# A change to a kernel

A Trainium2 kernel in Tile for eight cores. Each change is traced through the code before it is run; then its result is given, and at the end why.

## The inputs

From the reference program:

~~~python
D_MODEL = 2048
BATCH = 1
SEQ = 256
DEPTH = 1
CHUNK = 64
Q_BLOCK = 128
MIX_WIDTH = D_MODEL
ATTN_WIDTH = MIX_WIDTH // 2
RET_WIDTH = MIX_WIDTH - ATTN_WIDTH
ATTN_HEADS = 8
HEAD_DIM = ATTN_WIDTH // ATTN_HEADS
KV_HEADS = 2
KV_WIDTH = KV_HEADS * HEAD_DIM
IDX_HEADS = 16
IDX_DIM = 64
TOPK_MAX = 256
RET_HEADS = 8
RET_DK = RET_WIDTH // RET_HEADS
RET_DV = RET_WIDTH // RET_HEADS
ROT_BASE = 10000.0
N_GROUPS = 4
EXPERTS_PER_GROUP = 8
N_EXPERTS = N_GROUPS * EXPERTS_PER_GROUP
TOP_EXPERTS = 2
EXPERT_FF = D_MODEL // 4
EPS = 1e-6
IN_SPLITS = (ATTN_WIDTH, KV_WIDTH, KV_WIDTH,
             IDX_HEADS * IDX_DIM, IDX_DIM, IDX_HEADS,
             RET_WIDTH, RET_WIDTH, RET_WIDTH, RET_WIDTH)
IN_WIDTH = sum(IN_SPLITS)
kernel_name = "hybrid_dsa_retention_hmoe"
_drawn_inputs = setup_float32
def setup_float32(seed: int = 0) -> dict:
    key = jax.random.key(0)
    ks = jax.random.split(key, 16)
    f32 = jnp.float32
    def nrm(k, shape, fan_in):
        return jax.random.normal(k, shape, f32) * (fan_in ** -0.5)
    def gain(k, shape):
        return 1.0 + 0.01 * jax.random.normal(k, shape, f32)
    return {
        "x": jax.random.normal(ks[0], (BATCH, SEQ, D_MODEL), f32),
        "norm1_g": gain(ks[1], (DEPTH, D_MODEL)),
        "w_in": nrm(ks[2], (DEPTH, D_MODEL, IN_WIDTH), D_MODEL),
        "q_norm_g": gain(ks[3], (DEPTH, HEAD_DIM)),
        "k_norm_g": gain(ks[4], (DEPTH, HEAD_DIM)),
        "idx_k_ln_w": gain(ks[5], (DEPTH, IDX_DIM)),
        "idx_k_ln_b": 0.01 * jax.random.normal(ks[6], (DEPTH, IDX_DIM), f32),
        "ret_norm_g": gain(ks[7], (DEPTH, RET_WIDTH)),
        "w_out": nrm(ks[8], (DEPTH, MIX_WIDTH, D_MODEL), MIX_WIDTH),
        "norm2_g": gain(ks[9], (DEPTH, D_MODEL)),
        "w_group": nrm(ks[10], (DEPTH, D_MODEL, N_GROUPS), D_MODEL),
        "w_router": nrm(ks[11], (DEPTH, N_GROUPS, D_MODEL, EXPERTS_PER_GROUP), D_MODEL),
        "w1": nrm(ks[12], (DEPTH, N_EXPERTS, D_MODEL, EXPERT_FF), D_MODEL),
        "w3": nrm(ks[13], (DEPTH, N_EXPERTS, D_MODEL, EXPERT_FF), D_MODEL),
        "w2": nrm(ks[14], (DEPTH, N_EXPERTS, EXPERT_FF, D_MODEL), EXPERT_FF),
    }
def setup_float32(seed=0):
    import zlib
    import numpy as np
    out = dict(_drawn_inputs(seed))
    spreads = {}
    factors = {'q_norm_g': 5.297,
     'k_norm_g': 6.074,
     'idx_k_ln_b': 4.309,
     'ret_norm_g': 4.447,
     'norm2_g': 3.047}
    for name, (base, spread) in spreads.items():
        noise = np.random.default_rng([zlib.crc32(name.encode()), seed]).standard_normal(out[name].shape)
        drawn = base * np.exp(spread * noise) if base else spread * noise
        out[name] = __import__('jax').numpy.asarray(drawn.astype(out[name].dtype))
    for name, factor in factors.items():
        out[name] = (out[name] * factor).astype(out[name].dtype)
    return out
def setup_inputs():
    return {k: jnp.asarray(v).astype(jnp.bfloat16) for k, v in setup_float32(0).items()}
~~~

## The kernel

This version passes the check below.

~~~python
import ml_dtypes
import numpy as np
import concourse.bass as bass
from concourse import mybir
F32 = mybir.dt.float32
BF16 = mybir.dt.bfloat16
A = mybir.AluOpType
AF = mybir.ActivationFunctionType
AX = mybir.AxisListType
BF16_NP = ml_dtypes.bfloat16
GROUPS = [list(range(8))]
EPS = 1e-6
NEG = -1.0e30
DEPTH = 4
def input_shard_spec():
    return {}
def _tables():
    p = np.arange(128)
    ident = np.eye(128, dtype=np.float32)
    ones = np.ones((128, 128), np.float32)
    upper = (p[:, None] < p[None, :]).astype(np.float32)
    causal = (p[:, None] <= p[None, :]).astype(np.float32)
    g4 = ((p[:, None] % 32) == (p[None, :] % 32)).astype(np.float32)
    ssum = ((p[:, None] % 64) == np.arange(64)[None, :]).astype(np.float32)
    iota1 = np.broadcast_to(np.arange(1, 33, dtype=np.float32), (128, 32))
    half = 64
    inv = (1.0 / (np.float32(10000.0) ** np.linspace(0.0, 1.0, half, dtype=np.float32))).astype(np.float32)
    ang = (np.arange(256, dtype=np.float32)[:, None] * inv[None, :]).astype(np.float32)
    c, s = np.cos(ang.astype(np.float64)), np.sin(ang.astype(np.float64))
    shared = np.concatenate([ident, ones, causal, g4, iota1, upper, ssum], 1).astype(BF16_NP)
    rot = np.stack([c, s]).reshape(2, 2, 128, 64).transpose(2, 0, 1, 3).reshape(128, 256).astype(np.float32)
    lg = np.log1p(-np.exp2(-5.0 - np.arange(8)))
    core = []
    for r in range(8):
        sel = np.zeros((128, 2, 32), np.float32)
        for q in range(32):
            t = 32 * r + q
            sel[t % 128, t // 128, q] = 1.0
        vis = np.where(np.arange(4) <= r // 2, 0.0, NEG)
        vis = np.broadcast_to(vis, (128, 4))
        n = np.arange(256).reshape(2, 128).T
        gq = np.exp(lg[r] * n)
        gk = np.exp(-lg[r] * n) * 128.0 ** -0.5
        core.append(np.concatenate([sel.reshape(128, 64), vis, gq, gk], 1).astype(np.float32))
    return shared, rot, np.stack(core)
C_ID, C_ONE, C_CAU, C_G4, C_IO, C_F32, C_UP, C_SS, C_SH = 0, 128, 256, 384, 512, 544, 544, 672, 736
K_SEL, K_VIS, K_GQ, K_GK, K_N = 0, 64, 68, 70, 72
def kernel(tc, ins, outs):
    nc = tc.nc
    V, S, PE, G = nc.vector, nc.scalar, nc.tensor, nc.gpsimd
    shared_np, rot_np, core_np = _tables()
    shared_d = nc.inline_tensor(shared_np, "tab_shared")
    rot_d = nc.inline_tensor(rot_np, "tab_rot")
    core_d = nc.inline_tensor(core_np, "tab_core")
    pid = nc.partition_id()
    x_d = ins["x"][0]
    win = ins["w_in"][0]
    wout_d = ins["w_out"][0]
    with tc.sbuf_pool(name="sb", bufs=1) as sb, tc.psum_pool(name="pp", bufs=6) as pp, tc.psum_pool(name="pq", bufs=1) as pq:
        def T(name, shape, dt, off):
            return sb.tile(shape, dt, name=name, offset=off)
        def PS(shape, dt=F32, own=None):
            if own is None:
                full = pp.tile([128, 512], F32, name="bank", tag="bank")
            else:
                full = pq.tile([128, 512], F32, name=own, tag=own)
            n = int(np.prod(shape[1:]))
            if dt == F32:
                ap = full[0:shape[0], 0:n]
            else:
                ap = full[:].bitcast(dt)[0:shape[0], 0:n]
            if len(shape) == 3:
                ap = ap.rearrange("p (a b) -> p a b", a=shape[1])
            elif len(shape) == 4:
                ap = ap.rearrange("p (a b c) -> p a b c", a=shape[1], b=shape[2])
            return ap
        WB = 16384
        W0 = 65152
        wt = []
        for e in range(4):
            where = [W0 + (3 * e + i) * WB for i in range(3)] if e < 3 else [None, W0, W0 + WB]
            wt.append([T(f"w{i}_{e}", [128, 16, 512] if i < 2 else [128, 4, 2048], BF16, where[i]) if where[i] is not None else None for i in range(3)])
        split = [T("w0_3a", [128, 8, 512], BF16, 9216), T("w0_3b", [128, 8, 512], BF16, 30720)]
        def wcols(e, i, a, b):
            if e == 3 and i == 0:
                return split[a // 8][:, a % 8:a % 8 + b - a, :]
            return wt[e][i][:, a:b, :]
        E2 = W0 + 2 * 3 * WB
        xth = T("xth", [128, 16, 256], BF16, E2)
        xtl = T("xtl", [128, 16, 256], BF16, E2 + 8192)
        wr = T("wr", [128, 16, 512], BF16, E2 + 16384)
        o = E2 + 2 * WB
        qi = T("qi", [128, 8, 64], F32, o)
        tqs = T("tqs", [128, 256], F32, o + 2048)
        kT = T("kT", [128, 2, 256], F32, o + 3072)
        kTs = T("kTs", [128, 512], F32, o + 5120)
        ikn = T("ikn", [128, 2, 128], F32, o + 7168)
        ikT = T("ikT", [128, 256], F32, o + 8192)
        rd = T("rd", [128, 4, 256], F32, o + 9216)
        sc = T("sc", [128, 256], F32, o + 13312)
        mb = T("mb", [128, 256], F32, o + 14336)
        m8 = T("m8", [128, 8], F32, o + 15360)
        cstb = T("cstb", [128, C_SH], BF16, 0)
        cst = T("cst", [128, C_F32], F32, 1472)
        csn = T("csn", [128, 256], F32, 3648)
        cor = T("cor", [128, K_N], F32, 5696)
        vecT = T("vecT", [128, 32], F32, 5984)
        wrt = T("wrt", [128, 2, 36], F32, 6112)
        st = T("st", [128, 64], F32, 6400)
        st2 = T("st2", [128, 64], F32, 6656)
        g2b = T("g2b", [128, 256], F32, 6912)
        vrw2 = T("vrw2", [8, 128], BF16, 8896)
        vrow = T("vrow", [32, 128], BF16, 7936)
        wrb = T("wrb", [128, 4, 2, 8], BF16, 8192)
        wgb = T("wgb", [128, 2, 4], BF16, 8320)
        g2r = T("g2r", [1, 256], BF16, 8352)
        wsel = T("wsel", [128, 4], F32, 8864)
        xt = T("xt", [128, 2, 2048], BF16, 9216)
        wk = T("wk", [128, 16, 80], BF16, 17408)
        wqi = T("wqi", [128, 16, 256], BF16, 19968)
        rsrc = T("rsrc", [128, 8, 2, 128], F32, 30720)
        recvK = T("recvK", [128, 2, 640], F32, 38912)
        kvc = T("kvc", [128, 2, 518], F32, 44032)
        qis = T("qis", [128, 8, 2, 32], F32, 48192)
        pjK = T("pjK", [128, 2, 80], F32, 50240)
        eB = T("eB", [128, 32], F32, 50880)
        sele = T("sele", [128, 2, 32], F32, 51008)
        warm = T("warm", [128, 512], BF16, 38912)
        xsl = T("xsl", [128, 2, 256], BF16, 60032)
        x2 = T("x2", [128, 2, 256], F32, 61056)
        xg2 = T("xg2", [128, 2, 256], F32, 63104)
        rbuf = T("rbuf", [128, 8, 2, 128], F32, 9216)
        wo = T("wo", [128, 16, 256], BF16, 51712)
        sA = T("sA", [128, 2, 256], BF16, 25600)
        sB = T("sB", [128, 2, 256], BF16, 26624)
        rr = T("rr", [128, 4, 2, 128], F32, 30720)
        ro1 = T("ro1", [128, 2, 2, 128], F32, 34816)
        ro2 = T("ro2", [128, 2, 2, 128], F32, 36864)
        with nc.allow_low_precision("bf16 hi/lo pairs and expert activations"):
            V.memset(warm[:], 0.0)
            wps_ = PS([128, 512])
            for _ in range(12):
                PE.matmul(wps_, warm[:, 0:128], warm[:], start=True, stop=True)
            nc.sync.dma_start(out=xt[:, 0, :], in_=x_d[0:128, :])
            nc.sync.dma_start(out=vrow[0:16, :], in_=ins["norm1_g"][0].rearrange("(a b) -> a b", b=128))
            nc.sync.dma_start(out=cstb[:], in_=shared_d[:, :])
            nc.sync.dma_start(out=xt[:, 1, :], in_=x_d[128:256, :])
            def load_cols(w, start, n):
                nc.sync.dma_start(out=w[:], in_=win[:, bass.ds(start, n)].rearrange("(j p) f -> p j f", p=128))
            stream = []
            small = [
                (cor[:], core_d[bass.ds(pid, 1), :, :].rearrange("o p f -> p (o f)")),
                (vrw2[2:3, :].rearrange("p (r d) -> p r d", r=2), ins["idx_k_ln_w"][:, :].unsqueeze(1).broadcast_to([1, 2, 64])),
                (vrw2[3:4, :].rearrange("p (r d) -> p r d", r=2), ins["idx_k_ln_b"][:, :].unsqueeze(1).broadcast_to([1, 2, 64])),
                (vrw2[0:1, :], ins["q_norm_g"][:, :]),
                (vrw2[1:2, :], ins["k_norm_g"][:, :]),
                (vrw2[4:5, :], ins["ret_norm_g"][:, bass.ds(pid * 128, 128)]),
                (csn[:], rot_d[:, :]),
                (g2r[:], ins["norm2_g"][:, bass.ds(pid * 256, 256)]),
                (wgb[:], ins["w_group"][0, bass.ds(pid * 256, 256), :].rearrange("(p a) g -> p a g", a=2)),
                (wrb[:], ins["w_router"][0, :, bass.ds(pid * 256, 256), :].rearrange("g (p a) e -> p g a e", a=2)),
            ]
            def load_small():
                if small:
                    out, in_ = small.pop(0)
                    nc.sync.dma_start(out=out, in_=in_)
            def put(out, in_):
                d = nc.sync.dma_start(out=out, in_=in_)
                if len(stream) >= DEPTH:
                    tc.add_manual_dep(d.ins, stream[-DEPTH].ins.name, mybir.DependencyInfo(mybir.DependencyClass.Sync, mybir.DependencyReason.DATA))
                stream.append(d)
                load_small()
            load_cols(wk, pid * 74 + (pid // 7) * 1018 + 1024, 80)
            load_small()
            for c in range(2):
                nc.sync.dma_start(out=wqi[:, 8 * c:8 * c + 8, :], in_=win[1024 * c:1024 * c + 1024, bass.ds((pid % 4) * 256 + (pid // 4) * 1536, 256)].rearrange("(j p) f -> p j f", p=128))
                load_small()
            G.tensor_copy(xsl[:], xt[:, :, bass.ds(pid * 256, 256)])
            wr_src = win[:, bass.ds(pid * 512 + 2640, 512)].rearrange("(j p) f -> p j f", p=128)
            for c in range(8):
                put(wr[:, 2 * c:2 * c + 2, :], wr_src[:, 2 * c:2 * c + 2, :])
            def load_expert(e, which=(0, 1, 2)):
                for i in which:
                    load_part(e, i)
            def load_part(e, i):
                src = ins[("w1", "w3", "w2")[i]][0, bass.ds(pid * 4 + e, 1), :, :].rearrange("o (j p) f -> p (o j) f", p=128)
                for c in range(8):
                    if i < 2:
                        put(wcols(e, i, 2 * c, 2 * c + 2), src[:, 2 * c:2 * c + 2, :])
                    else:
                        n, f = c // 2, 2 * (c % 2)
                        put(wt[e][i][:, f:f + 2, 512 * n:512 * n + 512], src[:, f:f + 2, 512 * n:512 * n + 512])
            def keep_warm(n):
                fill = PS([128, 512])
                for _ in range(n):
                    PE.matmul(fill, cstb[:, 0:128], cstb[:, 128:640], start=True, stop=True)
            junk = T("junk", [128, 2048], BF16, 30720)
            S.preload_act_table_set("natural_log_exp_and_others")
            eps_t = st[:, 63:64]
            V.memset(eps_t, EPS)
            def rsqrt(out, in_, scale, refine=None):
                S.activation(out, in_, AF.Ln, bias=eps_t, scale=scale)
                S.activation(out, out, AF.Exp, scale=-0.5)
            def late(i, anchor=None):
                tc.add_manual_dep(i.ins, (anchor or last_x).ins.name, mybir.DependencyInfo(mybir.DependencyClass.NoSync, mybir.DependencyReason.DATA))
            ident = cst[:, C_ID:C_ID + 128]
            ones = cst[:, C_ONE:C_ONE + 128]
            identb = cstb[:, C_ID:C_ID + 128]
            G.tensor_copy(cst[:], cstb[:, 0:C_F32])
            vps = PS([128, 16], BF16)
            PE.transpose(vps, vrow[0:16, :], identb[0:16, 0:16])
            V.tensor_copy(vecT[:, 0:16], vps)
            g1T, qg, kg, lnw, lnb, rg_ = vecT[:, 0:16], vecT[:, 16:17], vecT[:, 17:18], vecT[:, 18:19], vecT[:, 19:20], vecT[:, 20:21]
            S.activation(junk[:], xt[:, 0, :], AF.Square, accum_out=st[:, 0:1])
            for k in range(16):
                tp = PS([128, 256], BF16)
                for t in range(2):
                    PE.transpose(tp[:, 128 * t:128 * t + 128], xt[:, t, 128 * k:128 * k + 128], identb)
                last_h = S.activation(xth[:, k, :], tp, AF.Copy, scale=g1T[:, k:k + 1])
                last_x = V.scalar_tensor_tensor(xtl[:, k, :], tp, g1T[:, k:k + 1], xth[:, k, :], A.mult, A.subtract)
            late(S.activation(junk[:], xt[:, 1, :], AF.Square, accum_out=st[:, 1:2]), last_h)
            rsqrt(st[:, 2:4], st[:, 0:2], 1.0 / 2048)
            V.tensor_scalar(st[:, 4:6], st[:, 0:2], EPS / 2048, EPS * EPS, A.mult, A.add)
            rstd1 = [st[:, 2:3], st[:, 3:4]]
            def project(w, n, evac):
                ps = [PS([128, n]) for _ in range(2)]
                for k in range(16):
                    for t in range(2):
                        for h, xx in enumerate((xth, xtl)):
                            PE.matmul(ps[t], xx[:, k, 128 * t:128 * t + 128], w[:, k, :], start=(k == 0 and h == 0), stop=(k == 15 and h == 1))
                for t in range(2):
                    evac(t, ps[t])
            def ag(dst, src, pat):
                with tc.collective(replica_groups=GROUPS, shared_outs=[dst], sems=1) as cc:
                    (sem,) = cc.sems
                    inc = cc.remote_dma_broadcast_einops(dst, src, remote_sem=sem, repeat=pat)
                    cc.wait_inc(sem, inc, acquire=[dst])
            def a2a(dst, src, pat):
                with tc.collective(replica_groups=GROUPS, shared_outs=[dst], sems=1) as cc:
                    (sem,) = cc.sems
                    inc = cc.remote_dma_broadcast_einops(dst, src, remote_sem=sem, rearrange=pat)
                    cc.wait_inc(sem, inc, acquire=[dst])
            load_expert(0)
            def evacK(t, ps):
                S.activation(pjK[:, t, :], ps, AF.Copy, scale=rstd1[t])
            mid_engines = {mybir.EngineType.PE, mybir.EngineType.DVE, mybir.EngineType.Activation}
            def project_qi(b):
                ps = PS([128, 256])
                for k in range(16):
                    for h, xx in enumerate((xth, xtl)):
                        PE.matmul(ps, wqi[:, k, 128 * b:128 * b + 128], xx[:, k, :], start=(k == 0 and h == 0), stop=(k == 15 and h == 1))
                V.tensor_copy(qis[:, :, b, :], ps.rearrange("p (s q) -> p s q", s=8))
            project(wk, 80, evacK)
            ag(recvK[:], pjK[:], "R p t c -> S p t (R c)")
            for b in range(2):
                project_qi(b)
            a2a(qi[:], qis[:].rearrange("p s b q -> p s (b q)"), "R p S f -> S p R f")
            wo_src = wout_d[:, bass.ds(pid * 256, 256)].rearrange("(j p) f -> p j f", p=128)
            for c in range(4):
                put(wo[:, 4 * c:4 * c + 4, :], wo_src[:, 4 * c:4 * c + 4, :])
            load_expert(1)
            csq = T("csq", [128, 2, 2, 2, 64], F32, 17408)
            sel = cor[:, K_SEL:K_SEL + 64].rearrange("p (t q) -> p t q", t=2)
            rep = T("rep", [128, 2, 4, 32], F32, o + 2048)
            rps = [PS([128, 512], own=f"rp{t}") for t in range(2)]
            ret_left = [(k, t, h) for k in range(16) for t in range(2) for h in range(2)]
            def ret_mm(n):
                for _ in range(min(n, len(ret_left))):
                    k, t, h = ret_left.pop(0)
                    PE.matmul(rps[t], (xth, xtl)[h][:, k, 128 * t:128 * t + 128], wr[:, k, :], start=(k == 0 and h == 0), stop=(k == 15 and h == 1), skip_group_check=True)
            bst = st2[:, 0:12].rearrange("p (t s) -> p t s", t=2)
            mv = st2[:, 12:16].rearrange("p (t s) -> p t s", t=2)
            vis = cor[:, K_VIS:K_VIS + 4]
            with tc.manual_schedule(engines=mid_engines):
                vps2 = PS([128, 5], BF16)
                PE.transpose(vps2, vrw2[0:5, :], identb[0:5, 0:5])
                V.tensor_copy(vecT[:, 16:21], vps2)
                for t in range(2):
                    V.tensor_copy(rep[:, t], sel[:, t].unsqueeze(1).broadcast_to([128, 4, 32]))
                    V.tensor_scalar(sele[:, t, :], sel[:, t, :], st[:, 4 + t:5 + t], None, A.mult)
                ret_mm(6)
                wps = PS([128, 16])
                for t in range(2):
                    PE.matmul(wps, rep[:, t].rearrange("p a b -> p (a b)"), recvK[:, t, 624:640], start=(t == 0), stop=(t == 1))
                for t in range(2):
                    V.bn_stats(bst[:, t], recvK[:, t, 560:624])
                    V.bn_aggr(mv[:, t], bst[:, t])
                rsqrt(st2[:, 16:18], mv[:, :, 1], 1.0)
                V.tensor_scalar(st2[:, 28:30], mv[:, :, 1], EPS, None, A.add)
                for p4 in range(4):
                    src = wps[32 * p4:32 * p4 + 32, :].rearrange("p (h q o) -> p q o h", h=2, q=4, o=2)[:, p4]
                    V.tensor_scalar(wsel[32 * p4:32 * p4 + 32, :].rearrange("p (o h) -> p o h", o=2), src, 1.0 / 32.0, None, A.mult)
                V.tensor_tensor(st2[:, 30:32], st2[:, 16:18], st2[:, 16:18], A.mult)
                V.tensor_tensor(st2[:, 30:32], st2[:, 30:32], st2[:, 28:30], A.mult)
                V.tensor_scalar(st2[:, 30:32], st2[:, 30:32], -0.5, 1.5, A.mult, A.add)
                V.tensor_tensor(st2[:, 16:18], st2[:, 16:18], st2[:, 30:32], A.mult)
                S.copy(kvc[:].rearrange("p t (r c) -> p t r c", r=7), recvK[:].rearrange("p t (r c) -> p t r c", r=8)[:, :, 0:7, 0:74])
                eps_ = PS([128, 32])
                for t in range(2):
                    PE.matmul(eps_, ones, sele[:, t, :], start=(t == 0), stop=(t == 1))
                ret_mm(6)
                kps = PS([128, 256])
                for t in range(2):
                    for d in range(2):
                        V.tensor_scalar(ikn[:, t, 64 * d:64 * d + 64], recvK[:, t, 560:624], mv[:, t, 0:1], st2[:, 16 + t:17 + t], A.subtract, A.mult)
                    PE.transpose(kps[:, 128 * t:128 * t + 128], ikn[:, t, :], ident)
                V.tensor_scalar(ikT[:], kps, lnw, lnb, A.mult, A.add)
                V.tensor_copy(eB[:], eps_)
                ktp = PS([128, 2, 256])
                for g in range(2):
                    for t in range(2):
                        PE.transpose(ktp[:, g, 128 * t:128 * t + 128], kvc[:, t, 128 * g:128 * g + 128], ident)
                ret_mm(1)
                dps = [PS([128, 2, 256]) for _ in range(2)]
                for od in range(2):
                    for hf in range(2):
                        PE.matmul(dps[od][:, hf, :], qi[64 * od:64 * od + 64, 4 + 2 * hf:6 + 2 * hf, :].rearrange("p a b -> p (a b)"), ikT[64 * od:64 * od + 64, :], start=True, stop=True)
                ktf, ktsf, ktpf = kT[:].rearrange("p a b -> p (a b)"), kTs[:], ktp.rearrange("p a b -> p (a b)")
                S.activation(ktsf, ktpf, AF.Square)
                S.copy(ktf, ktpf)
                for od in range(2):
                    for hf in range(2):
                        i = 2 * od + hf
                        V.tensor_scalar(rd[:, i, :], dps[od][:, hf, :], 0.0, wsel[:, i:i + 1], A.max, A.mult)
                ret_mm(4)
                nk = PS([128, 512])
                PE.matmul(nk, ones, ktsf, start=True, stop=True)
                sps = PS([128, 256])
                for i in range(4):
                    PE.matmul(sps, cst[:, C_G4:C_G4 + 128], rd[:, i, :], start=(i == 0), stop=(i == 3))
                rsqrt(ktsf, nk, 1.0 / 128)
                ret_mm(20)
                tqf, tqsf = qi[:, 0:4, :].rearrange("p a b -> p (a b)"), tqs[:]
                S.activation(tqsf, tqf, AF.Square)
                nq = PS([128, 256])
                PE.matmul(nq, ones, tqsf, start=True, stop=True)
                V.tensor_tensor(sc[:].rearrange("p (c k) -> p c k", c=4), sps.rearrange("p (c k) -> p c k", c=4), vis.unsqueeze(2).broadcast_to([128, 4, 64]), A.add)
                for r in range(8):
                    V.max(m8[:], sc[:])
                    V.match_replace(sc[:], m8[:], sc[:], -3.0e38)
                V.tensor_scalar(mb[:], sc[:], -2.0e38, NEG, A.is_gt, A.mult)
                V.scalar_tensor_tensor(tqsf.rearrange("p (a b) -> p a b", a=8), nq.rearrange("p (a b) -> p a b", a=8), 1.0 / 128, eB[:].unsqueeze(1).broadcast_to([128, 8, 32]), A.mult, A.add)
                S.activation(tqsf, tqsf, AF.Ln)
                S.activation(tqsf, tqsf, AF.Exp, scale=-0.5)
                V.scalar_tensor_tensor(ktf, ktf, kg, ktsf, A.mult, A.mult)
                V.scalar_tensor_tensor(tqf, tqf, qg, tqsf, A.mult, A.mult)
                ret_mm(12)
                sp = PS([128, 2, 256])
                for g in range(2):
                    PE.matmul(sp[:, g, :], qi[:, 2 * g:2 * g + 2, :].rearrange("p a b -> p (a b)"), kT[:, g, :], start=True, stop=True)
                ret_mm(64)
                sm = T("sm", [128, 2, 256], F32, o + 5120)
                V.scalar_tensor_tensor(sm[:], sp, 128.0 ** -0.5, mb[:].unsqueeze(1).broadcast_to([128, 2, 256]), A.mult, A.add)
                V.tensor_reduce(st2[:, 20:22], sm[:], AX.X, A.max, negate=True)
                pr = T("pr", [128, 2, 256], F32, o + 9216)
                for g in range(2):
                    S.activation(pr[:, g, :], sm[:, g, :], AF.Exp, bias=st2[:, 20 + g:21 + g], accum_out=st2[:, 22 + g:23 + g])
                V.reciprocal(st2[:, 24:26], st2[:, 22:24])
                for g in range(2):
                    V.tensor_scalar(pr[:, g, :], pr[:, g, :], st2[:, 24 + g:25 + g], None, A.mult)
                for i in range(2):
                    for t in range(2):
                        V.tensor_scalar(csq[:, i, :, t, :], csn[:].rearrange("p (c t d) -> p c t d", c=2, t=2)[:, :, t, :], cor[:, K_GQ + 2 * i + t:K_GQ + 2 * i + t + 1], None, A.mult)
                for t in range(2):
                    src = rps[t].rearrange("p (s f) -> p s f", s=4)
                    S.activation(rsrc[:, 0:4, t, :], src, AF.Copy, scale=rstd1[t])
                    V.tensor_scalar(rsrc[:, 4:8, t, :], src, rstd1[t], None, A.mult)
                ptp = PS([128, 2, 2, 128])
                for kt in range(2):
                    for g in range(2):
                        PE.transpose(ptp[:, kt, g, :], pr[:, g, 128 * kt:128 * kt + 128], ident)
                pT = T("pT", [128, 2, 2, 128], F32, o + 11264)
                S.copy(pT[:], ptp)
                ops = PS([128, 2, 128])
                for g in range(2):
                    for kt in range(2):
                        PE.matmul(ops[:, g, :], kvc[:, kt, 256 + 128 * g:384 + 128 * g], pT[:, kt, g, :], start=(kt == 0), stop=(kt == 1))
                opf = ops.rearrange("p a b -> p (a b)")
                S.copy(sA[:, 0, :], opf)
                V.tensor_tensor(sA[:, 1, :], opf, sA[:, 0, :], A.subtract)
                gps = PS([128, 256])
                PE.matmul(gps, cstb[0:1, C_ONE:C_ONE + 128], g2r[:], start=True, stop=True)
                V.tensor_copy(wrt[:, :, 0:4], wgb[:])
                V.tensor_copy(wrt[:, :, 4:36].rearrange("p a (g e) -> p a g e", g=4), wrb[:].rearrange("p g a e -> p a g e"))
                V.tensor_copy(g2b[:], gps)
                keep_warm(14)
            a2a(rbuf[:].rearrange("p r t c -> p r (t c)"), rsrc[:].rearrange("p s t c -> p s (t c)"), "R p S f -> S p R f")
            recvC = T("recvC", [128, 8, 512], BF16, 38912)
            ag(recvC[:], sA[:].rearrange("p a b -> p (a b)"), "R p f -> S p R f")
            rC = recvC[:].rearrange("p r (l h q) -> p r l h q", l=2, h=8)
            load_expert(2)
            with tc.manual_schedule(engines=mid_engines):
                for ti in (3, 0, 1, 2):
                    V.tensor_copy(rr[:, ti].rearrange("p t c -> p (t c)"), rbuf[:, bass.ds((pid // 4) + 2 * ti, 1), :, :].rearrange("p o t c -> p (o t c)"))
                gtp = PS([128, 256])
                for t in range(2):
                    PE.transpose(gtp[:, 128 * t:128 * t + 128], rr[:, 3, t, :], ident)
                rth = T("rth", [128, 256], F32, 27648 + 512)
                S.activation(rth[:], gtp, AF.Exp, scale=-1.0)
                rtp = PS([128, 2, 2, 128])
                for i in range(2):
                    rv, r1, r2 = [a[:, i].rearrange("p t (h d) -> p t h d", h=2) for a in (rr, ro1, ro2)]
                    cos_, sin_ = csq[:, i, 0], csq[:, i, 1]
                    V.tensor_tensor(r1, rv, cos_.unsqueeze(2).broadcast_to([128, 2, 2, 64]), A.mult)
                    for h in range(2):
                        V.tensor_tensor(r2[:, :, h, :], rv[:, :, 1 - h, :], sin_, A.mult)
                        V.tensor_tensor(r1[:, :, h, :], r1[:, :, h, :], r2[:, :, h, :], A.subtract if h == 0 else A.add)
                    for t in range(2):
                        PE.transpose(rtp[:, i, t, :], ro1[:, i, t, :], ident)
                V.tensor_scalar(rth[:], rth[:], 1.0, None, A.add)
                V.reciprocal(rth[:], rth[:])
                V.tensor_tensor(rth[:], rth[:], gtp, A.mult)
                V.tensor_scalar(rth[:], rth[:], rg_, None, A.mult)
                rqk = T("rqk", [128, 2, 256], F32, 36864)
                S.copy(rqk[:], rtp.rearrange("p i t c -> p i (t c)"))
                inp = PS([128, 2, 256])
                PE.matmul(inp[:, 0, :], rqk[:, 1, 0:128], rqk[:, 0, :], start=True, stop=True)
                PE.matmul(inp[:, 1, 128:256], rqk[:, 1, 128:256], rqk[:, 0, 128:256], start=True, stop=True)
                inn = T("inn", [128, 384], F32, 34816)
                cau = cst[:, C_CAU:C_CAU + 128]
                V.tensor_tensor(inn[:, 0:128], inp[:, 0, 0:128], cau, A.mult)
                S.copy(inn[:, 128:256], inp[:, 0, 128:256])
                V.tensor_tensor(inn[:, 256:384], inp[:, 1, 128:256], cau, A.mult)
                rop = PS([128, 256])
                PE.matmul(rop[:, 0:128], rr[:, 2, 0, :], inn[:, 0:128], start=True, stop=True)
                PE.matmul(rop[:, 128:256], rr[:, 2, 0, :], inn[:, 128:256], start=True, stop=False)
                PE.matmul(rop[:, 128:256], rr[:, 2, 1, :], inn[:, 256:384], start=False, stop=True)
                rsq = T("rsq", [128, 256], F32, 36864)
                S.activation(rsq[:], rop, AF.Square)
                keep_warm(2)
                rnp = PS([128, 256])
                PE.matmul(rnp, ones, rsq[:], start=True, stop=True)
                V.tensor_tensor(rth[:], rth[:], rop, A.mult)
                rs2 = T("rs2", [128, 256], F32, 34816)
                rsqrt(rs2[:], rnp, 1.0 / 128)
                V.tensor_tensor(rs2[:], rs2[:], rth[:], A.mult)
                S.copy(sB[:, 0, :], rs2[:])
                V.tensor_tensor(sB[:, 1, :], rs2[:], sB[:, 0, :], A.subtract)
                mps = [PS([128, 256], own=f"rp{t}") for t in range(2)]
                for h in range(8):
                    for l in range(2):
                        for r in range(8):
                            j = 32 * (r % 4)
                            PE.matmul(mps[r // 4][j:j + 32, :], rC[:, r, l, h, :], wo[:, h, :], start=(h == 0 and l == 0), stop=False, tile_position=(0, j), skip_group_check=True)
                keep_warm(12)
            recvD = T("recvD", [128, 8, 512], BF16, 17408)
            ag(recvD[:], sB[:].rearrange("p a b -> p (a b)"), "R p f -> S p R f")
            rD = recvD[:].rearrange("p r (l n) -> p r l n", l=2)
            load_part(3, 0)
            for r in range(8):
                for l in range(2):
                    for t in range(2):
                        PE.matmul(mps[t], rD[:, r, l, 128 * t:128 * t + 128], wo[:, 8 + r, :], start=False, stop=(r == 7 and l == 1), skip_group_check=True)
            for t in range(2):
                V.tensor_tensor(x2[:, t, :], mps[t], xsl[:, t, :], A.add)
            V.tensor_tensor(xg2[:], x2[:], g2b[:].unsqueeze(1).broadcast_to([128, 2, 256]), A.mult)
            xgb = T("xgb", [128, 2, 256], BF16, 25600)
            S.copy(xgb[:], xg2[:])
            Lp = T("Lp", [128, 2, 37], F32, 26624)
            junk2 = T("junk2", [128, 256], F32, 47104)
            for t in range(2):
                S.activation(junk2[:], x2[:, t, :], AF.Square, accum_out=Lp[:, t, 36:37])
            xtp = PS([128, 2, 256])
            for d in range(2):
                for t in range(2):
                    PE.transpose(xtp[:, d, 128 * t:128 * t + 128], xg2[:, t, :].rearrange("p (c a) -> p a c", a=2)[:, d, :], ident)
            xg2T = T("xg2T", [128, 2, 256], F32, 48128)
            V.tensor_copy(xg2T[:], xtp)
            lps = PS([128, 2, 36])
            for t in range(2):
                for d in range(2):
                    PE.matmul(lps[:, t, :], xg2T[:, d, 128 * t:128 * t + 128], wrt[:, d, :], start=(d == 0), stop=(d == 1))
            V.tensor_copy(Lp[:, :, 0:36], lps)
            keep_warm(18)
            recvX = T("recvX", [128, 2, 2048], BF16, 38912)
            recvL = T("recvL", [128, 8, 74], F32, 55808)
            with tc.collective(replica_groups=GROUPS, shared_outs=[recvL[:], recvX[:]], sems=2) as cc:
                s1, s2 = cc.sems
                i1 = cc.remote_dma_broadcast_einops(recvL[:], Lp[:].rearrange("p t f -> p (t f)"), remote_sem=s1, repeat="R p f -> S p R f")
                i2 = cc.remote_dma_broadcast_einops(recvX[:], xgb[:], remote_sem=s2, repeat="R p t c -> S p t (R c)")
                cc.wait_inc(s1, i1, acquire=[recvL[:]])
                cc.wait_inc(s2, i2, acquire=[recvX[:]])
            q0 = 28160
            Ls = T("Ls", [128, 2, 37], F32, q0)
            em = T("em", [128, 2, 32], F32, q0 + 320)
            selm = T("selm", [128, 2, 32], F32, q0 + 576)
            comb = T("comb", [128, 2, 32], F32, q0 + 832)
            posm = T("posm", [128, 2, 32], F32, q0 + 1088)
            selb = T("selb", [128, 2, 32], BF16, q0 + 1344)
            rt = T("rt", [128, 64], F32, q0 + 1472)
            V.tensor_reduce(Ls[:].rearrange("p t f -> p (t f)"), recvL[:].rearrange("p r f -> p f r"), AX.X, A.add)
            rsqrt(rt[:, 0:2], Ls[:, :, 36], 1.0 / 2048)
            for t in range(2):
                V.tensor_scalar(Ls[:, t, 0:36], Ls[:, t, 0:36], rt[:, t:t + 1], None, A.mult)
            lg = Ls[:, :, 0:4]
            V.tensor_reduce(rt[:, 2:4], lg, AX.X, A.max)
            gx = rt[:, 8:16].rearrange("p (t g) -> p t g", t=2)
            V.tensor_tensor(gx, lg, rt[:, 2:4].unsqueeze(2).broadcast_to([128, 2, 4]), A.subtract)
            pen = rt[:, 16:24].rearrange("p (t g) -> p t g", t=2)
            V.tensor_scalar(pen, gx, 0.0, NEG, A.is_lt, A.mult)
            S.activation(gx, gx, AF.Exp)
            V.reduce_sum(rt[:, 4:6], gx, axis=AX.X)
            V.tensor_tensor(em[:].rearrange("p t (g e) -> p t g e", g=4), Ls[:, :, 4:36].rearrange("p t (g e) -> p t g e", g=4), pen.unsqueeze(3).broadcast_to([128, 2, 4, 8]), A.add)
            v8 = rt[:, 24:40].rearrange("p (t k) -> p t k", t=2)
            for t in range(2):
                V.max(v8[:, t, :], em[:, t, :])
            V.tensor_tensor(selm[:], em[:], v8[:, :, 1:2].broadcast_to([128, 2, 32]), A.is_ge)
            V.tensor_copy(selb[:], selm[:])
            V.tensor_tensor(em[:], em[:], v8[:, :, 0:1].broadcast_to([128, 2, 32]), A.subtract)
            S.activation(comb[:], em[:], AF.Exp)
            V.tensor_tensor(rt[:, 40:42], v8[:, :, 1], v8[:, :, 0], A.subtract)
            S.activation(rt[:, 40:42], rt[:, 40:42], AF.Exp)
            V.scalar_tensor_tensor(rt[:, 40:42], rt[:, 40:42], 1.0, rt[:, 4:6], A.add, A.mult)
            V.reciprocal(rt[:, 40:42], rt[:, 40:42])
            V.tensor_tensor(comb[:], comb[:], selm[:], A.mult)
            V.tensor_tensor(comb[:], comb[:], rt[:, 40:42].unsqueeze(2).broadcast_to([128, 2, 32]), A.mult)
            pps = PS([128, 2, 32])
            oneb, upb = cstb[:, C_ONE:C_ONE + 128], cstb[:, C_UP:C_UP + 128]
            PE.matmul(pps[:, 0, :], upb, selb[:, 0, :], start=True, stop=True)
            PE.matmul(pps[:, 1, :], oneb, selb[:, 0, :], start=True, stop=False)
            PE.matmul(pps[:, 1, :], upb, selb[:, 1, :], start=False, stop=True)
            keep_warm(6)
            V.scalar_tensor_tensor(posm[:], pps, 1.0, selm[:], A.add, A.mult)
            iota1 = cst[:, C_IO:C_IO + 32]
            go = T("go", [128, 2, 4, 32], BF16, q0 + 1728)
            pos_o = T("pos_o", [128, 2, 4], F32, q0 + 2240)
            for t in range(2):
                V.tensor_copy(pos_o[:, t, :], posm[:, t, bass.ds(pid * 4, 4)])
                V.tensor_tensor(go[:, t], pos_o[:, t, :].unsqueeze(2).broadcast_to([128, 4, 32]), iota1.unsqueeze(1).broadcast_to([128, 4, 32]), A.is_equal)
                V.tensor_scalar(go[:, t], go[:, t], rt[:, t:t + 1], None, A.mult)
            XgT = T("XgT", [128, 16, 128], BF16, 17408)
            for c in (0, 2, 1, 3):
                gp = PS([128, 4, 128])
                for d in range(4):
                    dt_ = 4 * c + d
                    for t in range(2):
                        PE.matmul(gp[:, d, :], recvX[:, t, 128 * dt_:128 * dt_ + 128], go[:, t].rearrange("p e s -> p (e s)"), start=(t == 0), stop=(t == 1))
                S.copy(XgT[:, 4 * c:4 * c + 4, :], gp)
            ssb = cstb[:, C_SS:C_SS + 64]
            fin = T("fin", [128, 2, 256], BF16, 60032)
            ab = [T(f"ab{i}", [128, 512], BF16, 25600 + 1024 * i) for i in range(2)]
            th = [T(f"th{i}", [128, 4, 32], F32, 58176 + 512 * i) for i in range(2)]
            mid = [T(f"mid{i}", [128, 4, 32], BF16, 59200 + 256 * i if i < 3 else 30432) for i in range(4)]
            def s1_mm(e):
                pa = PS([128, 512])
                for k in range(8):
                    for kh in range(2):
                        for w in range(2):
                            j = 2 * kh + w
                            PE.matmul(pa[32 * j:32 * j + 32, :], XgT[:, 8 * kh + k, 32 * e:32 * e + 32], wcols(e, w, 8 * kh + k, 8 * kh + k + 1)[:, 0, :], start=(k == 0), stop=(k == 7), tile_position=(0, 32 * j))
                S.copy(ab[e % 2][:], pa)
            def s1_act(e):
                i = e % 2
                pt = PS([128, 4, 64])
                for f in range(4):
                    PE.matmul(pt[:, f, :], ab[i][:, 128 * f:128 * f + 128], ssb, start=True, stop=True)
                S.activation(th[i][:], pt[:, :, 0:32], AF.Exp, scale=-1.0)
                V.tensor_scalar(th[i][:], th[i][:], 1.0, None, A.add)
                V.reciprocal(th[i][:], th[i][:])
                V.tensor_tensor(th[i][:], th[i][:], pt[:, :, 0:32], A.mult)
                V.tensor_tensor(mid[e][:], th[i][:], pt[:, :, 32:64], A.mult)
            def stage2():
                for n in range(4):
                    py = PS([96, 512])
                    for f in range(4):
                        for e in range(3):
                            PE.matmul(py[32 * e:32 * e + 32, :], mid[e][:, f, :], wt[e][2][:, f, 512 * n:512 * n + 512], start=(f == 0), stop=(f == 3), tile_position=(0, 32 * e))
                    if n % 2:
                        S.copy(Y[:, 512 * n:512 * n + 512], py)
                    else:
                        V.tensor_copy(Y[:, 512 * n:512 * n + 512], py)
            CG = T("CG", [128, 2, 32, 32], BF16, 47104)
            for t in range(2):
                V.tensor_tensor(CG[:, t], posm[:, t, :].unsqueeze(2).broadcast_to([128, 32, 32]), iota1.unsqueeze(1).broadcast_to([128, 32, 32]), A.is_equal)
                G.tensor_tensor(CG[:, t], CG[:, t], comb[:, t, :].unsqueeze(2).broadcast_to([128, 32, 32]), A.mult)
            CG3 = T("CG3", [128, 2, 8, 4, 32], BF16, 51712)
            for t in range(2):
                G.tensor_copy(CG3[:, t], CG[:, t].rearrange("p (r e) s -> p r e s", r=8)[:, :, 3:4, :].broadcast_to([128, 8, 4, 32]))
            B = W0 + 3 * WB
            with tc.manual_schedule(engines=mid_engines):
                s1_mm(0)
                s1_mm(1)
                s1_act(0)
            load_part(3, 1)
            load_part(3, 2)
            with tc.manual_schedule(engines=mid_engines):
                s1_mm(2)
                s1_act(1)
            CT3 = T("CT3", [128, 8, 256], BF16, B + 8192)
            Y3 = T("Y3", [128, 2048], BF16, B + 12288)
            recvY3 = T("recvY3", [128, 8, 256], BF16, B + 16384)
            recvY = T("recvY", [96, 8, 256], BF16, B + 20480)
            CT = T("CT", [96, 8, 256], BF16, 21504)
            def transposed(dst, n, src):
                for h in range(4):
                    cp = PS([n, 2, 256], BF16)
                    for r in range(2):
                        for t in range(2):
                            PE.transpose(cp[:, r, 128 * t:128 * t + 128], src(2 * h + r, t), identb)
                    S.copy(dst[:, 2 * h:2 * h + 2, :], cp)
            with tc.manual_schedule(engines=mid_engines):
                transposed(CT, 96, lambda r, t: CG[:, t, 4 * r:4 * r + 3, :].rearrange("p e s -> p (e s)"))
                s1_act(2)
                transposed(CT3, 128, lambda r, t: CG3[:, t, r].rearrange("p e s -> p (e s)"))
                Y = T("Y", [96, 2048], BF16, 47104)
                stage2()
                s1_mm(3)
                s1_act(3)
            a2a(recvY[:], Y[:].rearrange("p (s c) -> p s c", s=8), "R p S c -> S p R c")
            fp = [PS([128, 256], own=f"rp{t}") for t in range(2)]
            with tc.manual_schedule(engines=mid_engines):
                for n in range(4):
                    py = PS([128, 512])
                    for f in range(4):
                        PE.matmul(py[32 * f:32 * f + 32, :], mid[3][:, f, :], wt[3][2][:, f, 512 * n:512 * n + 512], start=True, stop=True, tile_position=(0, 32 * f))
                    if n % 2:
                        S.copy(Y3[:, 512 * n:512 * n + 512], py)
                    else:
                        V.tensor_copy(Y3[:, 512 * n:512 * n + 512], py)
                for t in range(2):
                    for r in range(8):
                        PE.matmul(fp[t], CT[:, r, 128 * t:128 * t + 128], recvY[:, r, :], start=(r == 0), stop=False, skip_group_check=True)
                keep_warm(2)
            a2a(recvY3[:], Y3[:].rearrange("p (s c) -> p s c", s=8), "R p S c -> S p R c")
            recvF = [T(f"recvF{t}", [128, 2048], BF16, B + 4096 * t) for t in range(2)]
            with tc.collective(replica_groups=GROUPS, shared_outs=[recvF[0][:], recvF[1][:]], sems=2) as cc:
                incs = []
                for t in range(2):
                    for r in range(8):
                        PE.matmul(fp[t], CT3[:, r, 128 * t:128 * t + 128], recvY3[:, r, :], start=False, stop=(r == 7), skip_group_check=True)
                    V.tensor_tensor(fin[:, t, :], fp[t], x2[:, t, :], A.add)
                    incs.append(cc.remote_dma_broadcast_einops(recvF[t][:], fin[:, t, :], remote_sem=cc.sems[t], repeat="R p c -> S p (R c)"))
                for t in range(2):
                    cc.wait_inc(cc.sems[t], incs[t], acquire=[recvF[t][:]])
            for t in range(2):
                eng = nc.sync if t == 0 else S
                eng.dma_start(out=outs[0][0, 128 * t:128 * t + 128, :], in_=recvF[t][:])
~~~

## The check

Each version is built for the chip and then run in the instruction-level simulator with its race detector on. The run must end, and the outputs must be finite and agree with the reference within bounds. A version can fail by a data race, a semaphore race, a deadlock, NaN or inf, wrong values, a read of memory that it has not written, or a refusal by the build. The simulator fills memory that was never written with NaN and refuses most reads of bytes that still belong to an earlier tile. Tile gives a tile its slot at its first write; tiles of one tag take their slots in the order in which the code first writes them, while other ready work may be reordered; a deadlock over slots is found when the kernel is built.

## Change 1, to the kernel above

~~~diff
--- before.py
+++ after.py
@@ -390,8 +390,10 @@
             rC = recvC[:].rearrange("p r (l h q) -> p r l h q", l=2, h=8)
             load_expert(2)
             with tc.manual_schedule(engines=mid_engines):
-                for ti in (3, 0, 1, 2):
-                    V.tensor_copy(rr[:, ti].rearrange("p t c -> p (t c)"), rbuf[:, bass.ds((pid // 4) + 2 * ti, 1), :, :].rearrange("p o t c -> p (o t c)"))
+                def mine(ti):
+                    return rbuf[:, bass.ds((pid // 4) + 2 * ti, 1), :, :].rearrange("p o t c -> p (o t) c")
+                for ti in (3, 2):
+                    S.copy(rr[:, ti], mine(ti))
                 gtp = PS([128, 256])
                 for t in range(2):
                     PE.transpose(gtp[:, 128 * t:128 * t + 128], rr[:, 3, t, :], ident)
@@ -399,7 +401,7 @@
                 S.activation(rth[:], gtp, AF.Exp, scale=-1.0)
                 rtp = PS([128, 2, 2, 128])
                 for i in range(2):
-                    rv, r1, r2 = [a[:, i].rearrange("p t (h d) -> p t h d", h=2) for a in (rr, ro1, ro2)]
+                    rv, r1, r2 = [a.rearrange("p t (h d) -> p t h d", h=2) for a in (mine(i), ro1[:, i], ro2[:, i])]
                     cos_, sin_ = csq[:, i, 0], csq[:, i, 1]
                     V.tensor_tensor(r1, rv, cos_.unsqueeze(2).broadcast_to([128, 2, 2, 64]), A.mult)
                     for h in range(2):
@@ -447,33 +449,31 @@
             ag(recvD[:], sB[:].rearrange("p a b -> p (a b)"), "R p f -> S p R f")
             rD = recvD[:].rearrange("p r (l n) -> p r l n", l=2)
             load_part(3, 0)
-            for r in range(8):
-                for l in range(2):
-                    for t in range(2):
-                        PE.matmul(mps[t], rD[:, r, l, 128 * t:128 * t + 128], wo[:, 8 + r, :], start=False, stop=(r == 7 and l == 1), skip_group_check=True)
-            for t in range(2):
-                V.tensor_tensor(x2[:, t, :], mps[t], xsl[:, t, :], A.add)
-            V.tensor_tensor(xg2[:], x2[:], g2b[:].unsqueeze(1).broadcast_to([128, 2, 256]), A.mult)
             xgb = T("xgb", [128, 2, 256], BF16, 25600)
-            S.copy(xgb[:], xg2[:])
             Lp = T("Lp", [128, 2, 37], F32, 26624)
             junk2 = T("junk2", [128, 256], F32, 47104)
-            for t in range(2):
-                S.activation(junk2[:], x2[:, t, :], AF.Square, accum_out=Lp[:, t, 36:37])
-            xtp = PS([128, 2, 256])
-            for d in range(2):
-                for t in range(2):
-                    PE.transpose(xtp[:, d, 128 * t:128 * t + 128], xg2[:, t, :].rearrange("p (c a) -> p a c", a=2)[:, d, :], ident)
             xg2T = T("xg2T", [128, 2, 256], F32, 48128)
-            V.tensor_copy(xg2T[:], xtp)
-            lps = PS([128, 2, 36])
-            for t in range(2):
-                for d in range(2):
-                    PE.matmul(lps[:, t, :], xg2T[:, d, 128 * t:128 * t + 128], wrt[:, d, :], start=(d == 0), stop=(d == 1))
-            V.tensor_copy(Lp[:, :, 0:36], lps)
-            keep_warm(18)
             recvX = T("recvX", [128, 2, 2048], BF16, 38912)
             recvL = T("recvL", [128, 8, 74], F32, 55808)
+            with tc.manual_schedule(engines=mid_engines):
+                for t in range(2):
+                    for r in range(8):
+                        for l in range(2):
+                            PE.matmul(mps[t], rD[:, r, l, 128 * t:128 * t + 128], wo[:, 8 + r, :], start=False, stop=(r == 7 and l == 1), skip_group_check=True)
+                xtp = [PS([128, 2, 128]) for _ in range(2)]
+                lps = PS([128, 2, 36])
+                for t in range(2):
+                    V.tensor_tensor(x2[:, t, :], mps[t], xsl[:, t, :], A.add)
+                    V.tensor_tensor(xg2[:, t, :], x2[:, t, :], g2b[:], A.mult)
+                    S.activation(junk2[:], x2[:, t, :], AF.Square, accum_out=Lp[:, t, 36:37])
+                    for d in range(2):
+                        PE.transpose(xtp[t][:, d, :], xg2[:, t, :].rearrange("p (c a) -> p a c", a=2)[:, d, :], ident)
+                    S.copy(xg2T[:, t, :], xtp[t].rearrange("p d c -> p (d c)"))
+                    for d in range(2):
+                        PE.matmul(lps[:, t, :], xg2T[:, t, 128 * d:128 * d + 128], wrt[:, d, :], start=(d == 0), stop=(d == 1))
+                    V.tensor_copy(Lp[:, t, 0:36], lps[:, t, :])
+                S.copy(xgb[:], xg2[:])
+                keep_warm(18)
             with tc.collective(replica_groups=GROUPS, shared_outs=[recvL[:], recvX[:]], sems=2) as cc:
                 s1, s2 = cc.sems
                 i1 = cc.remote_dma_broadcast_einops(recvL[:], Lp[:].rearrange("p t f -> p (t f)"), remote_sem=s1, repeat="R p f -> S p R f")
@@ -559,7 +559,7 @@
                 V.reciprocal(th[i][:], th[i][:])
                 V.tensor_tensor(th[i][:], th[i][:], pt[:, :, 0:32], A.mult)
                 V.tensor_tensor(mid[e][:], th[i][:], pt[:, :, 32:64], A.mult)
-            def stage2():
+            def stage2(Y):
                 for n in range(4):
                     py = PS([96, 512])
                     for f in range(4):
@@ -599,16 +599,19 @@
                             PE.transpose(cp[:, r, 128 * t:128 * t + 128], src(2 * h + r, t), identb)
                     S.copy(dst[:, 2 * h:2 * h + 2, :], cp)
             with tc.manual_schedule(engines=mid_engines):
+                s1_act(2)
                 transposed(CT, 96, lambda r, t: CG[:, t, 4 * r:4 * r + 3, :].rearrange("p e s -> p (e s)"))
-                s1_act(2)
-                transposed(CT3, 128, lambda r, t: CG3[:, t, r].rearrange("p e s -> p (e s)"))
                 Y = T("Y", [96, 2048], BF16, 47104)
-                stage2()
-                s1_mm(3)
-                s1_act(3)
+                stage2(Y)
             a2a(recvY[:], Y[:].rearrange("p (s c) -> p s c", s=8), "R p S c -> S p R c")
             fp = [PS([128, 256], own=f"rp{t}") for t in range(2)]
             with tc.manual_schedule(engines=mid_engines):
+                transposed(CT3, 128, lambda r, t: CG3[:, t, r].rearrange("p e s -> p (e s)"))
+                s1_mm(3)
+                s1_act(3)
+                for t in range(2):
+                    for r in range(8):
+                        PE.matmul(fp[t], CT[:, r, 128 * t:128 * t + 128], recvY[:, r, :], start=(r == 0), stop=False, skip_group_check=True)
                 for n in range(4):
                     py = PS([128, 512])
                     for f in range(4):
@@ -617,9 +620,6 @@
                         S.copy(Y3[:, 512 * n:512 * n + 512], py)
                     else:
                         V.tensor_copy(Y3[:, 512 * n:512 * n + 512], py)
-                for t in range(2):
-                    for r in range(8):
-                        PE.matmul(fp[t], CT[:, r, 128 * t:128 * t + 128], recvY[:, r, :], start=(r == 0), stop=False, skip_group_check=True)
                 keep_warm(2)
             a2a(recvY3[:], Y3[:].rearrange("p (s c) -> p s c", s=8), "R p S c -> S p R c")
             recvF = [T(f"recvF{t}", [128, 2048], BF16, B + 4096 * t) for t in range(2)]
~~~

### Trace

1. The hunks in order.
(a) The four V copies `rbuf`→`rr` become two `S.copy` calls for ti 3 and 2.
(b) `rv` reads `mine(i)` (rbuf) instead of `rr[:, i]`.
(c) The out-projection tail moves into a `manual_schedule` block, split by t: mps (rp0, rp1), x2, xg2, junk2, Lp, two `xtp` banks, lps, xg2T with a new index order, and xgb. The `T` calls for recvX and recvL move up.
(d) `stage2` takes `Y` as an argument.
(e) `s1_act(2)` moves ahead of the CT transposes, and `stage2(Y)` follows them.
(f) CT3, `s1_mm(3)` and `s1_act(3)` move after `a2a(recvY…)`; the fp matmuls come before the Y3 matmuls.

2. Hunk (a): are unwritten parts of `rr` still read? Remaining readers are `rr[:, 3, t, :]` (gtp) and `rr[:, 2, 0, :]`, `rr[:, 2, 1, :]` (rop). Both are written by `for ti in (3, 2)`. `rr[:, 0:2]` has no reader left, because `rv` was its only one.

3. Shape of `mine(ti)`: the slice is [128, 1, 2, 128], and "p o t c -> p (o t) c" gives [128, 2, 128]. `rr[:, ti]` is [128, 2, 128]. The row index is pid//4 + 2·ti: for pid 0, ti 3 it is 6; for pid 7, ti 3 it is 7, the last of 8 rows. The index matches the old one.

4. Is a register-offset operand on ScalarE legal, and is one on a VectorE `tensor_tensor`? Both operands lie in SBUF at 4-byte alignment, partitions start at 0, and ScalarE reads SBUF. `pid` is used in dynamic slices for vector, gpsimd and sync elsewhere; ScalarE is a new user of it. Nothing printed restricts the expression to an engine. A small uncertainty stays here.

5. Hunk (b): for i=0, `mine(0)` split as "p t (h d)" is [128, 2, 2, 64], against cos broadcast to [128, 2, 2, 64]; `rv[:, :, 1 - h, :]` is [128, 2, 64] against sin [128, 2, 64]. Row order equals the old copy, so i=0 is q and i=1 is k.

6. Does something overwrite rbuf before these later reads? rbuf spans 9216–17408. Its next tenant is `w0_3a` at 9216 (8192 bytes), written by `load_part(3, 0)`, which follows in the code; its slot waits for every rbuf accessor, including the new V reads. recvD and csq start at 17408. rr, ro1 and ro2 (30720–38912) overlay rsrc, whose reader is the earlier a2a; the first rr write is now on ACT, and that dependency is tracked whichever engine writes.

7. Order inside that block: ACT does the two copies, later `rth` Exp after gtp; PE transposes rr[:, 3] after the copies; V begins with r1 directly from rbuf. ACT waits for no V or PE work before its copies, so no cycle forms.

8. Hunk (c): mps accumulation. The earlier block leaves `stop=False` groups in rp0 and rp1. The new loops run t=0 with r=0..7, l=0..1 and then t=1; stop falls on r=7, l=1. Each t keeps 16 matmuls in its own bank, with `start=False`, so bits are not cleared and the sums are unchanged. V reads mps[0] while PE writes mps[1]: different banks, hence no collision.

9. The xg2T index. The old form put d first and t inside; the new form has `xtp[t][:, d, :]`, copied to `xg2T[:, t, :]` as (d c), so d occupies columns 128d..128d+127. The matmul takes `xg2T[:, t, 128 * d:128 * d + 128]` with `wrt[:, d, :]`. For t=1, d=1: columns 128–255 of row t=1, channel parity a=1, tokens of t=1. Consistent. Row t of xg2T is filled whole before each read.

10. lps holds both t in one bank. PE writes t=0, V copies `lps[:, 0, :]`, then PE writes t=1 with `start=True`. Could PE collide with V's read? They are same-tensor, same-bank accesses of two engines, which Tile serialises. The Trainium skill's PSUM page says `first_mm` clears bits, not data, so even lps[:, 0] would stay intact; its group is closed by then.

11. Deadlock in that block. PE: mps, xtp[0], lps t=0, xtp[1], lps t=1, warm. V: x2[0], xg2[0], Lp0, x2[1], xg2[1], Lp1. ACT: Square0, xg2T0, Square1, xg2T1, xgb. PE's lps t=0 needs ACT's xg2T0, which needs xtp[0]; V's Lp0 needs lps t=0; PE's xtp[1] needs xg2[1], after Lp0; each edge points backward in the listed order. Acyclic.

12. PSUM slots: first writes come as xtp[0], lps, xtp[1], fill: four of six slots. Older banks have all their readers earlier. No cycle over slots.

13. Overlays in (c). Lp (26624, 296 bytes) covers sB, and xgb (25600) covers sA; both were sources of earlier collectives, and first writes still follow them. recvX (38912–47104) covers recvC, read by the rC matmuls. recvL (55808–58176) lies over wo (51712–59904), last read by the mps matmuls. Moving `T` calls changes nothing, since a slot is taken at the first write, inside the collective. All xgb and Lp writes precede the sends.

14. Hunks (d), (e): `stage2` runs after Y is defined, with Y passed in. Y (47104–51200) replaces CG, read by CT's transposes and by the G copies into CG3; both precede in code. CG3 (51712–55808) is not under Y, so delayed CT3 transposes find it intact. `s1_act(2)` reads ab[0], written by `s1_mm(2)`; mid[0..2] are ready before `stage2`.

15. Hunk (f): CT3 sits at B+8192 and Y3 at B+12288, both inside w0_1 (B to B+16384); recvY (B+20480) and recvY3 (B+16384) lie in w1_1. Readers of both are in `s1_mm(1)`, earlier. `s1_mm(3)` reads XgT (17408–21504), which CT (21504–25600) does not touch, and w1_3 at W0, w0_3a and w0_3b, all loaded by earlier code. ab[1] was last read by `s1_act(1)`. mid[3] (30432–30688) precedes the Y3 matmuls.

16. Does PE waiting for recvY before Y3 create a cross-core cycle? Sending recvY needs Y, which every core produces in the block before. Y3's exchange needs the fp matmuls to have passed, and those need only recvY. No core's Y depends on another's Y3. fp starts at r=0 in rp0 and rp1, mps having been read by x2; CT3 adds later with `start=False`, and the interleaved py matmuls use bank slots.

17. Weighing: shapes, overlays, accumulation flags and waits all close. The riskiest new access is V reading `mine(ti)` from rbuf later than before; it is closed by `load_part(3, 0)` being the next writer of 9216 and following in code. The version is forecast to pass, with a small remainder on the ScalarE dynamic offset.

Verdict before the run: it passes the check (chance of passing: 88 in 100).

### Result

The version passed the check.

## Why change 1 passed

A near version deadlocked:

~~~text
concourse.bass_interp.DeadlockException: Deadlock detected!
Tile Y_1306 (needed by I-1356, InstTensorCopy from kernel.py::571) is waiting for a slot of tag 'offset=57344 bytes=4096 bufs=1 align_bytes=32' of pool 'sb' (bufs=1); live tiles on the bytes of that tag's free slots: x2_163.
If tiles on the same bytes must be live at the same time, give one of them other bytes, for example with offset= or a larger ring window.
Core 0, ins I-1384, InstTensorCopy from kernel.py::571 deadlocked waiting for instruction I-1356, InstTensorCopy from kernel.py::571 to start in instruction I-1384
[cut]
~~~

From that version to this one:

~~~diff
--- before.py
+++ after.py
@@ -560,5 +560,5 @@
                 V.tensor_tensor(th[i][:], th[i][:], pt[:, :, 0:32], A.mult)
                 V.tensor_tensor(mid[e][:], th[i][:], pt[:, :, 32:64], A.mult)
-            def stage2():
+            def stage2(Y):
                 for n in range(4):
                     py = PS([96, 512])
@@ -599,9 +599,9 @@
                             PE.transpose(cp[:, r, 128 * t:128 * t + 128], src(2 * h + r, t), identb)
                     S.copy(dst[:, 2 * h:2 * h + 2, :], cp)
-            Y = T("Y", [96, 2048], BF16, 57344)
             with tc.manual_schedule(engines=mid_engines):
                 s1_act(2)
                 transposed(CT, 96, lambda r, t: CG[:, t, 4 * r:4 * r + 3, :].rearrange("p e s -> p (e s)"))
-                stage2()
+                Y = T("Y", [96, 2048], BF16, 47104)
+                stage2(Y)
             a2a(recvY[:], Y[:].rearrange("p (s c) -> p s c", s=8), "R p S c -> S p R c")
             fp = [PS([128, 256], own=f"rp{t}") for t in range(2)]
~~~

The riskiest place is the buffer that `stage2(Y)` fills. `Y = T("Y", [96, 2048], BF16, 47104)` takes 4096 bytes, 47104 to 51200, exactly those of `CG`. `CG`'s last readers are the Pool copies into `CG3` and the `transposed(CT, …)` transposes. All stand earlier in the code and none needs `Y`, so the slot comes free. The delayed CT3 transposes read `CG3`, at 51712 to 55808, which `Y` does not touch.

The near version put `Y` at 57344, hence 57344 to 61440. `x2` lies at 61056 to 63104, so 384 bytes overlap. The message names this pair: `Y_1306`, needed by I-1356, waits for a slot and the live tile is `x2_163`. `x2` is last read in `V.tensor_tensor(fin[:, t, :], fp[t], x2[:, t, :], A.add)`. That `fp` needs `recvY`, which is sent from `Y`. So `Y` waits for `x2`'s release, and the release waits for `Y`.

The rule, from the message and the check's text, is that a tile gets its slot at its first write, once no live tile holds those bytes. The deadlock is found while building, so nothing reaches a chip. Change 1 on a chip: not run.

The trace in hindsight. Step 14 decided it: `Y` over `CG`, with both kinds of reader earlier in the code and `CG3` clear of `Y`. Step 17 ranks the late `rbuf` reads as riskiest, while the near run shows the choice of bytes for `Y` to be a place that really breaks. The trace did not ask whether `x2`, alive until `fin`, touches `Y`; with `Y` ending at 51200 and `x2` starting at 61056 it does not. Step 4 left a doubt on a register offset read by ScalarE; the pass settles it for the build and simulator only, not for the chip.

To carry over. When a change moves the stage that fills a tile at a fixed offset, add up that tile's bytes and check that no tile written earlier on them has a last read that itself depends on the new tile's data.
